# A change to a kernel

A Trainium2 kernel in raw Bass. Each change is traced through the code before it is run; then its result is given, and at the end why.

## The inputs

From the reference program:

~~~python
D_MODEL = 1024
BATCH = 1
SEQ = 512
DEPTH = 2
CHUNK = 64
Q_BLOCK = 128
N_MIXERS = 2
N_MLA_LAYERS = (DEPTH + 1) // 2
N_GDN_LAYERS = DEPTH // 2
MLA_HEADS = D_MODEL // 128
MLA_NOPE = 128
MLA_ROPE = 64
MLA_V = 128
MLA_Q_LORA = 3 * D_MODEL // 8
MLA_KV_LORA = D_MODEL // 4
ROPE_THETA = 10000.0
GDN_HEADS = D_MODEL // 128
GDN_DK = 128
GDN_DV = 128
GDN_CONV = 4
D_FF = 4 * D_MODEL
NORM_EPS = 1e-6
MAX_POS_OFFSET = 65536
kernel_name = 'hybrid_mla_gdn_sandwich_adaln'
~~~

The reference program's inputs, by name, type and shape:

~~~text
x: float32 [1, 512, 1024]
c: float32 [1, 1024]
positions: int32 [1, 512]
ada_w: float32 [2, 1024, 6144]
ada_b: float32 [2, 6144]
sandwich_g: float32 [2, 4, 1024]
mla_w_in: float32 [1, 1024, 704]
mla_q_norm_g: float32 [1, 384]
mla_kv_norm_g: float32 [1, 256]
mla_w_uq: float32 [1, 384, 1536]
mla_w_ukv: float32 [1, 256, 2048]
mla_w_o: float32 [1, 1024, 1024]
gdn_w_in: float32 [1, 1024, 4112]
gdn_conv_w: float32 [1, 4, 3072]
gdn_a_log: float32 [1, 8]
gdn_dt_bias: float32 [1, 8]
gdn_out_norm_g: float32 [1, 128]
gdn_w_o: float32 [1, 1024, 1024]
ffn_w1: float32 [2, 1024, 4096]
ffn_w2: float32 [2, 4096, 1024]
~~~

## The kernel

This version passes the check below. Parts that the changes do not touch are left out, as marked.

~~~python
from contextlib import ExitStack
import numpy as np
import concourse.bass as bass
from concourse import mybir
F32 = mybir.dt.float32
F32R = mybir.dt.float32r
I32 = mybir.dt.int32
ALU = mybir.AluOpType
ACT = mybir.ActivationFunctionType
AX = mybir.AxisListType
P = 128
D = 1024
SEQ = 512
KD = D // P
TT = SEQ // P
HEADS = 8
# ... lines 17 to 22 left out
KQ = Q_LORA // P
# ... lines 24 to 26 left out
EPS = 1e-6
# ... lines 28 to 61 left out
def build(nc, a, out):
# ... lines 63 to 67 left out
    with root:
        sems = {}
        def sem(name):
            if name not in sems:
                sems[name] = root.enter_context(nc.semaphore(name))
            return sems[name]
        def sb(stack, name, shape, dt=F32, side="left"):
            return stack.enter_context(nc.sbuf_tensor(name, shape, dt, side=side))
        bank = [root.enter_context(nc.psum_tensor(f"bank{i}", [P, 512], F32)) for i in range(8)]
        sum_bank, mod_bank = bank[6], bank[7]
# ... lines 78 to 86 left out
        sq = [sb(root, f"sq{i}", [P, SEQ]) for i in range(2)]
# ... lines 88 to 92 left out
        def load_weights(sp, n, src, g=0):
# ... lines 94 to 96 left out
            for part in src if isinstance(src, list) else [src]:
                k, cols = part.shape[1:]
                dst = w_raw[n % 2][:, 0:size[n]].rearrange("p (k n) -> p k n", k=k)[:, :, at:at + cols]
                sp.dma_start(dst, part).then_inc(w_loaded[n % 2], 16)
# ... lines 101 to 162 left out
        def load_ada(sp, m, g=0):
# ... lines 164 to 166 left out
            slot = ada_slot(m)
# ... lines 168 to 173 left out
            sp.dma_start(ada_slots[slot], src).then_inc(ada_loaded[slot], 16)
# ... lines 175 to 183 left out
        def first_multiply(dve, d):
# ... lines 185 to 187 left out
            for k in range(1, KD):
                dve.wait_ge(ada_step, KD * d + k)
                dve.scalar_tensor_tensor(acc, ada_slots[ada_slot(m)][:, k], c_act[:, k:k + 1], acc,
                                         ALU.mult, ALU.add).then_inc(ada_step, 1)
# ... lines 192 to 198 left out
        def ada_first_finish(dve):
            dve.wait_ge(ada_reduced, len(ADA_SHARED))
            dve.wait_ge(ada_direct_done, N_DIRECT)
            dve.tensor_tensor(coef[:, 0, 0:2 * ADA_FIRST], mod_bank[:, 0:2 * ADA_FIRST],
                              vec[:, V_ADAB:V_ADAB + 2 * ADA_FIRST], ALU.add).then_inc(ada_done, ADA_FIRST)
        def ada_multiply(dve, m, g=0):
# ... lines 205 to 208 left out
            for k in range(1, KD):
                dve.wait_ge(ada_step, KD * (m - N_DIRECT) + k + KD * 8 * g)
                dve.scalar_tensor_tensor(acc, ada_raw[m % 2][:, k], c_act[:, k:k + 1], acc,
                                         ALU.mult, ALU.add).then_inc(ada_step, 1)
# ... lines 213 to 218 left out
        def ada_finish(dve, m, g=0):
            dve.wait_ge(ada_reduced, m + 1 - N_DIRECT + 8 * g)
            dve.reduce_sum(ada_sum[:], mod_bank[:, 0:2 * P].rearrange("p (i k) -> p i k", k=P), AX.X).then_inc(ada_summed, 1)
            dve.wait_ge(ada_summed, m + 1 - ADA_FIRST + 8 * g)
            dve.tensor_tensor(coef[:].rearrange("p l c -> p (l c)")[:, bass.ds(2 * m + 16 * g, 2)], ada_sum[:],
                              vec[:, bass.ds(V_ADAB + 2 * m + 16 * g, 2)], ALU.add).then_inc(ada_done, 1)
# ... lines 225 to 228 left out
        def square_tiles(act, src, n, name, b=0):
            for k in range(n):
                if k >= 2:
                    act.wait_ge(sem(name + "_summed"), n * b + k - 1)
                act.activation(sq[k % 2][:], src[:, k], ACT.Square).then_inc(sem(name + "_squared"), 1)
        def sum_tiles(pe, n, name, b=0, ps=None):
            for k in range(n):
                sum_tile(pe, k, n, name, b, ps or sum_bank)
        def sum_tile(pe, k, n, name, b, ps):
            pe.wait_ge(sem(name + "_squared"), n * b + k + 1)
            for t in range(TT):
                last = pe.matmul(ps[:, t:t + 1], sq[k % 2][:, P * t:P * t + P], ones[:, 0:1],
                                 start=k == 0 and t == 0, stop=k == n - 1, skip_group_check=True)
            last.then_inc(sem(name + "_summed"), 1)
        def root_of_mean(act, n, name, scale, b=0, ps=None):
            ps = ps or sum_bank
            act.wait_ge(sem(name + "_summed"), n * (b + 1))
            act.activation(rms_tok[:, 0:TT], ps[:, 0:TT], ACT.Sqrt, bias=bias_t[:, 0:1], scale=scale).then_inc(sem(name + "_root"), 1)
# ... lines 247 to 257 left out
        def scale_h(dve, b, inv_rms, hf, xr, h_hi, h_lo):
            for k in range(KD):
# ... lines 260 to 262 left out
                if k >= 1:
                    rest_h(dve, b, k - 1, hf, h_hi, h_lo)
            rest_h(dve, b, KD - 1, hf, h_hi, h_lo)
        def rest_h(dve, b, k, hf, h_hi, h_lo):
            dve.wait_ge(h_hi_ready, KD * b + k + 1)
            dve.tensor_tensor(h_lo[:, k], hf[k % 2][:], h_hi[:, k].bitcast(F32), ALU.subtract).then_inc(h_lo_ready, 1)
        def modulate_h(act, b, l, s, hf, xr, h_hi):
            fac, shift = section(l, s + 1), section(l, s)
            for k in range(KD):
# ... lines 272 to 274 left out
                act.activation(hf[k % 2][:], xr[k % 2][:], ACT.Identity, bias=shift[:, k:k + 1],
                               scale=fac[:, k:k + 1]).then_inc(hf_ready, 1)
                act.wait_ge(hf_ready, KD * b + k + 1)
                act.activation(h_hi[:, k], hf[k % 2][:], ACT.Copy).then_inc(h_hi_ready, 1)
        yr_ready, x_new, factors_ready = sem("yr_ready"), sem("x_new"), sem("factors_ready")
        ADDS = KD - 2
        def square_y(act, b, t, src):
# ... lines 282 to 293 stand in the diff
                    pe.wait_ge(sem(name + "_added"), ADDS * (b + 1))
                else:
                    pe.wait_ge(sem(name + "_squared"), KD * (b + 1))
                for t in range(TT):
                    last = pe.matmul(ps[:, t:t + 1], sq[part][:, P * t:P * t + P], ones[:, 0:1],
                                     start=part == 0 and t == 0, stop=part == 1, skip_group_check=True)
            last.then_inc(sem(name + "_summed"), 1)
        def edge_pe(pe, b, nxt):
# ... lines 302 to 311 stand in the diff
                round_weights(act, n_round)
                if beside:
# ... lines 314 to 324 stand in the diff
            g_fac = section(l, s)
            dve.tensor_tensor(g_fac, g_fac, gain(l, 1 if s == 2 else 3), ALU.mult).then_inc(factors_ready, 1)
            if nxt:
                nl, ns = nxt
                dve.scalar_tensor_tensor(section(nl, ns + 1), section(nl, ns + 1), 1.0,
                                         gain(nl, 0 if ns == 0 else 2), ALU.add, ALU.mult).then_inc(factors_ready, 1)
            dve.wait_ge(factors_ready, 1 + 2 * b + (2 if nxt else 1))
            inverse_of_root(dve, "edge_y", b)
            dve.wait_ge(sem("edge_y_spread"), b + 1)
            for k in range(KD + 1):
                if k < KD:
                    if k >= 2:
                        dve.wait_ge(x_new, KD * b + k - 1)
                    dve.scalar_tensor_tensor(xr[k % 2][:], y[:, k], g_fac[:, k:k + 1], sum_bank[:],
                                             ALU.mult, ALU.mult).then_inc(yr_ready, 1)
                if k:
                    dve.wait_ge(yr_ready, KD * b + k)
                    dve.tensor_tensor(x[:, k - 1], x[:, k - 1], xr[(k - 1) % 2][:], ALU.add).then_inc(x_new, 1)
            dve.wait_ge(x_new, KD * (b + 1))
            if nxt:
# ... lines 345 to 347 left out
                inverse_of_root(dve, "edge_x", b)
                dve.wait_ge(sem("edge_x_spread"), b + 1)
                scale_h(dve, b + 1, mod_bank, hf, xr, h_hi, h_lo)
# ... lines 351 to 373 left out
        hf = [y[:, i] for i in range(2)]
# ... lines 375 to 378 left out
        def rope_dve(dve, ps, dst, base, done):
# ... lines 380 to 387 left out
            dve.tensor_tensor(dst, t0, t1, ALU.add).then_inc(done, 1)
            dve.wait_ge(done, base + 7)
        with nc.Block() as block:
# ... lines 391 to 475 left out
            def _(act):
# ... lines 477 to 480 left out
                for k in range(KD):
# ... lines 482 to 486 left out
                    act.activation(sq[k % 2][:], x[:, k], ACT.Square).then_inc(sem("first_x_squared"), 1)
# ... lines 488 to 497 left out
                for n in range(N_IN, N_UQ):
                    for t in range(2 * n, min(2 * n + 2, KQ + KKV)):
# ... lines 500 to 502 left out
                        slot = sq[t % 2 if t < KQ else (t - KQ) % 2]
                        act.activation(slot[:], bank[t % 4][:], ACT.Square).then_inc(
# ... lines 505 to 515 left out
            def _(dve):
                dve.memset(bias_t[:, 0:1], EPS).then_inc(sem("eps_set"), 1)
                dve.memset(bias_t[:, 1:2], P * EPS).then_inc(sem("eps_set"), 1)
# ... lines 519 to 766 left out
        def out_projection_parts(name, n0, s_hi, s_lo, ada_at, edge, s_ready=None):
# ... lines 768 to 774 left out
            def op_pe(pe):
# ... lines 776 to 795 left out
                            ada_reduce(pe, m)
# ... lines 797 to 803 stand in the diff
                    for i in range(2):
                        t = 2 * (n - n0) + i
                        act.wait_ge(tile_done, tiles_to[n0] + t + 1)
                        square_y(act, edge, t, bank[t % 4][:])
# ... lines 808 to 816 left out
        def out_projection(name, n0, s_hi, s_lo, ada_at, edge):
            op_sp, op_pe, op_pool, op_act, op_dve = out_projection_parts(name, n0, s_hi, s_lo, ada_at, edge)
# ... lines 819 to 836 left out
        def mlp(name, l, n0, f_hi, f_lo, with_ada):
            edge = 2 * l
# ... lines 839 to 842 left out
            usq = [sb(u_stack, f"{name}_usq{i}", [P, SEQ], side="right") for i in range(2)]
# ... lines 844 to 854 left out
            with nc.Block() as block:
                @block.sync
                def _(sp):
                    def body(g, final):
                        for j in range(8):
# ... lines 860 to 862 left out
                            elif n0 + 24 + j + 2 < N_END:
# ... lines 864 to 868 left out
                def _(pe):
                    edge_pe(pe, edge, True)
                    def body(g, final):
                        for j in range(8):
# ... lines 873 to 875 left out
                            if j == 0:
                                for k in range(KD):
                                    pe.wait_ge(h_lo_ready, KD * (edge + 1) + k + 1)
# ... lines 879 to 902 left out
                                ada_reduce(pe, ADA_MLP + 7, g)
# ... lines 904 to 913 stand in the diff
                    def body(g, final):
                        for j in range(8):
                            for i in range(2 if j < 4 else 0):
# ... lines 917 to 922 left out
                                act.activation(u_hi[:, t], relu[t % 2][:], ACT.Square).then_inc(u_rounded, 1)
                            for t in range(2 * j - 8, 2 * j - 6) if final and j >= 4 else ():
                                act.wait_ge(y_added, y0 + 2 + 24 + t + 1)
                                square_y(act, edge + 1, t, y[:, t])
# ... lines 927 to 930 left out
                def _(dve):
                    if l:
                        dve.wait_ge(x_back, 16)
                    edge_dve(dve, edge, (l, 2), (l, 3), usq, relu, f_hi, f_lo, n0 + 1)
                    def body(g, final):
                        for j in range(8):
                            if has_ada(j, final):
                                ada_multiply(dve, ADA_MLP + j, g)
                            if j < 4:
                                for i in range(2):
                                    t = 2 * j + i
                                    dve.wait_ge(relu_done, u0 + t + 1 + 8 * g)
                                    dve.tensor_tensor(usq[t % 2][:], relu[t % 2][:], relu[t % 2][:],
# ... lines 944 to 946 left out
                                    dve.tensor_tensor(u_lo[:, t], usq[t % 2][:], u_hi[:, t].bitcast(F32),
# ... lines 948 to 950 left out
                            else:
                                for i in range(2):
# ... lines 953 to 955 left out
                                    dve.tensor_tensor(y[:, t - 8], y[:, t - 8], bank[4 + t % 2][:],
                                                      ALU.add).then_inc(y_added, 1)
# ... lines 958 to 965 left out
        N_TILES = 24
# ... lines 967 to 974 stand in the diff
        def over_tiles(v):
# ... lines 976 to 983 left out
        def gdn(h_hi, h_lo):
# ... lines 985 to 989 left out
            (g_, beta, g_cum, e_g, e_end, to_end, key_sq, key_ln, key_inv, g_key, kb_scale, ke_scale, q_eps, o_rms) = (
                sb(st, v, [P, TT, HEADS]) for v in (
                    "g_", "beta", "g_cum", "e_g", "e_end", "to_end", "key_sq", "key_ln", "key_inv", "g_key", "kb_scale",
                    "ke_scale", "q_eps", "o_rms"))
# ... lines 994 to 1004 left out
            hf, xr = [lt[:, i] for i in range(2)], [lt[:, 2 + i] for i in range(2)]
# ... lines 1006 to 1008 left out
            ba_f = inv[0:2 * HEADS, 7, :]
# ... lines 1010 to 1016 stand in the diff
            head_squared, head_summed = sem("head_squared"), sem("head_summed")
            norm_dve, norm_act = sem("norm_dve"), sem("norm_act")
            k_turned, k_used = sem("k_turned"), sem("k_used")
            gram, diff, gram_exp, masked, q_decayed, lt_ready, qk_ready, aq_ready = (
# ... lines 1021 to 1027 left out
            inv_zero, work_zero, w_ready, w_masked, step_ready, stepped = (
                sem("inv_" + v) for v in ("zeroed", "work_zero", "w_ready", "w_masked", "step_ready", "stepped"))
# ... lines 1030 to 1038 left out
            def flat32(v):
                return v.rearrange("p t h -> p (t h)")
            def group_of(v, g):
                return v[:, :, GROUP * g:GROUP * g + GROUP]
            def conv_dst(T):
                return kt[:, T] if T < FIRST_Q else q[:, T - FIRST_Q] if T < FIRST_V else v_conv[:, T % 2]
# ... lines 1045 to 1054 left out
            def square_of(v, m, i, j):
                v = v.rearrange("p (b s) -> p b s", s=2 * m * (BLOCK + 1))
                at = BLOCK * i + j
                return v[:, :, at:at + BLOCK * m].rearrange("p b (i w) -> p b i w", w=BLOCK)[:, :, :, 0:m]
            def gather_blocks(eng, g):
                eng.wait_ge(lt_ready, GROUP * g + GROUP)
                for b in range(8):
                    eng.dma_start(u_kept[g, b].rearrange("n (j i) -> j n i", i=BLOCK), diagonal(lt, g, b)).then_inc(
                        blocks_out[g], 16)
            with nc.Block() as block:
# ... lines 1065 to 1113 left out
                def _(pe):
# ... lines 1115 to 1127 left out
                    def sum_of(T):
                        pe.wait_ge(head_squared, T + 1)
                        if T == GROUP or T == FIRST_Q:
                            pe.wait_ge(norm_dve, 1 if T == GROUP else 5)
# ... lines 1132 to 1135 left out
                        last.then_inc(head_summed, 1)
                    def turn_k(h):
                        pe.wait_ge(conv_silu, h + 1)
                        pe.wait_ge(norm_dve, 4 if h < GROUP else 8)
# ... lines 1140 to 1148 left out
                    def gram_of(h):
                        pe.wait_ge(k_used, 2 * h + 1)
                        if h:
                            pe.wait_ge(gram_exp, 2 * h - 1)
# ... lines 1153 to 1156 left out
                        for t in range(TT):
                            tok = slice(P * t, P * t + P)
                            last = pe.matmul(kk_bank[:, tok], kt[:, h, tok], kb[:, h, tok], start=True, stop=True)
                        last.then_inc(gram, 1)
                    def query_of(h):
                        pe.wait_ge(conv_silu, FIRST_Q + h + 1)
                        if h:
                            pe.wait_ge(aq_ready, h)
                        for t in range(TT):
                            tok = slice(P * t, P * t + P)
                            last = pe.matmul(qk_bank[:, tok], kt[:, h, tok], q[:, h, tok], start=True, stop=True)
                        last.then_inc(qk_ready, 1)
                    def turn_v(h):
                        pe.wait_ge(conv_silu, FIRST_V + h + 1)
# ... lines 1171 to 1173 left out
                            pe.wait_ge(k_used, 2 * HEADS)
                        for t in range(TT):
# ... lines 1176 to 1189 stand in the diff
                            for t in range(TT):
                                half = P // 2 * (TT * i + t)
                                tok = slice(P * t, P * t + P)
                                if l < 6:
                                    last = pe.matmul(packed(w_bank[:, half:half + P // 2], l), lt[:, h, tok],
                                                     halves(inv[:, h, tok], l, 0), start=True, stop=True)
                                else:
                                    first, second = slice(P * t, P * t + 64), slice(P * t + 64, P * t + P)
                                    last = pe.matmul(w_bank[64:P, half:half + 64], lt[0:64, h, second], inv[0:64, h, first],
                                                     start=True, stop=True)
# ... lines 1200 to 1214 stand in the diff
                            half = P // 2 * j
                            tok = slice(P * t, P * t + P)
                            w = work[:, 2 * u + i, tok]
                            if l == 4:
                                pe.matmul(packed(step_bank[:, half:half + P // 2], l), inv_t[:, h, tok],
                                          halves(w, l, 0), start=True, stop=True)
                            elif l == 5:
                                pe.matmul(step_bank[0:64, half:half + 32], inv_t[0:64, h, P * t:P * t + 64], w[0:64, 0:32],
                                          start=True, stop=True)
                            if l < 6:
                                last = pe.matmul(packed(step_t_bank[:, half:half + P // 2], l), w,
                                                 halves(inv_t[:, h, tok], l, 1), start=True, stop=True)
                            else:
                                last = pe.matmul(step_t_bank[0:64, half:half + 64], w[64:P, 0:64],
                                                 inv_t[64:P, h, P * t + 64:P * t + P], start=True, stop=True)
                        if part == 2:
# ... lines 1231 to 1241 left out
                    def new_values(t, g):
                        if t:
                            pe.wait_ge(r_ready, 2 * (t - 1) + g + 1)
                        else:
                            pe.wait_ge(stepped, 12)
# ... lines 1247 to 1254 left out
                    def outputs(t, g):
# ... lines 1256 to 1258 left out
                        else:
                            pe.wait_ge(aq_ready, HEADS)
# ... lines 1261 to 1277 left out
                    def sum_outputs(t, g):
                        pe.wait_ge(o_squared, 2 * t + g + 1)
                        if t == 0:
                            pe.wait_ge(norm_dve, 9)
# ... lines 1282 to 1296 left out
                    for T in range(2, SCAN_AT):
                        if 0 <= T - 3 < FIRST_V:
                            sum_of(T - 3)
                        if T == 6:
                            pe.wait_ge(gate_step, 12)
                            pe.matmul(bank[3][:, 0:32], const[:, C_TRI:C_TRI + P], flat32(g_[:]), start=True, stop=True)
                            pe.matmul(bank[3][:, 32:64], ones[:], flat32(g_[:]), start=True, stop=True).then_inc(gate_pe, 1)
# ... lines 1304 to 1371 left out
                    for h in range(HEADS):
                        if h == 0:
                            pe.wait_ge(state_ready, 6)
                        elif h < 3:
# ... lines 1376 to 1381 left out
                        last.then_inc(on_rows, 1)
# ... lines 1383 to 1389 stand in the diff
                        pool.memset(y16[:, 0:PITCH:BLOCK + 1], 1.0).then_inc(y_init, 1)
# ... lines 1391 to 1394 left out
                    for T in range(GRAM_AT, 26):
# ... lines 1396 to 1402 left out
                        if 0 <= h < HEADS:
# ... lines 1404 to 1410 stand in the diff
                            pool.wait_ge(aq_ready, GROUP * (g + 1))
# ... lines 1412 to 1416 left out
                        for g in range(2):
                            if LEVEL_AT[g] - 1 <= T < LEVEL_AT[g] + 2:
                                at = 3 * g + T - LEVEL_AT[g] + 1
# ... lines 1420 to 1424 left out
                    for h in range(HEADS):
                        pool.wait_ge(z_done, h + 1)
                        pool.wait_ge(o_kept, 4 + h // GROUP + 1)
                        part = slice(0, P * (TT - 1))
                        pool.tensor_tensor(vb[:, h, part], vb[:, h, part], z[:, h, part], ALU.mult).then_inc(oz_ready, 1)
                    op_pool(pool)
                @block.scalar
                def _(act):
                    def first_tap(T):
                        act.wait_ge(tile_done, tile0 + T + 1)
                        if T >= FIRST_V + 2:
                            act.wait_ge(v_turned_, T - FIRST_V - 1)
# ... lines 1437 to 1441 left out
                    def square(T):
                        act.wait_ge(conv_silu, T + 1)
                        if T >= 2:
                            act.wait_ge(head_summed, T - 1)
                        act.activation(sq[T % 2][:], conv_dst(T), ACT.Square).then_inc(head_squared, 1)
                    def key_norm(g):
                        act.wait_ge(norm_dve, 4 * g + 1)
# ... lines 1449 to 1451 left out
                    def decays(h):
                        act.wait_ge(diff, h + 1)
                        act.activation(inv_t[:, h], grow_bank[:], ACT.Exp).then_inc(gram_exp, 1)
                        act.wait_ge(masked, h + 1)
                        act.activation(inv[:, h], inv[:, h], ACT.Exp).then_inc(gram_exp, 1)
# ... lines 1457 to 1464 left out
                    edge_act(act, 1, (1, 0), hf, xr, h_hi, n0 + 1, round_ba)
# ... lines 1466 to 1473 stand in the diff
                        if T < FIRST_Z:
# ... lines 1475 to 1477 left out
                        if T:
# ... lines 1479 to 1484 stand in the diff
                            act.activation(head_in[:, 0], head_in[:, 0], ACT.Exp).then_inc(gate_act, 1)
# ... lines 1486 to 1504 left out
                    def square_outputs(t, g):
# ... lines 1506 to 1508 left out
                        act.activation(sq[g][:], o_bank[g][:], ACT.Square).then_inc(o_squared, 1)
# ... lines 1510 to 1512 left out
                    for t in range(TT):
# ... lines 1514 to 1519 left out
                        elif t == 1:
                            silu_z(3)
                            round_weights(act, n0 + 15)
                        elif t == 2:
# ... lines 1524 to 1537 left out
                def _(dve):
# ... lines 1539 to 1544 left out
                    def convolve(T):
                        dve.wait_ge(conv_first, T + 1)
                        dst, ps = conv_dst(T), tile_bank(T)
                        for j in range(1, CONV):
                            if j > 1:
                                dve.wait_ge(conv_step, 3 * T + j - 1)
                            dve.scalar_tensor_tensor(dst[:, j:], ps[:, 0:SEQ - j], conv_tap(T, CONV - 1 - j), dst[:, j:],
                                                     ALU.mult, ALU.add).then_inc(conv_step, 1)
                    def key_squares(g):
                        dve.wait_ge(head_summed, GROUP * (g + 1))
                        ps = norm_bank[:, 0:32].rearrange("p (t h) -> p t h", h=HEADS)
                        dve.tensor_scalar(group_of(key_sq, g), group_of(ps, g), EPS, None, ALU.add).then_inc(norm_dve, 1)
                    def key_scales(g):
                        dve.wait_ge(norm_act, 2 * g + 2)
                        dve.wait_ge(gate_act, 9)
                        dve.scalar_tensor_tensor(group_of(g_key, g), group_of(key_ln, g), 0.5, group_of(g_cum, g),
                                                 ALU.mult, ALU.add).then_inc(norm_dve, 1)
                        dve.scalar_tensor_tensor(group_of(kb_scale, g), group_of(beta, g), -1.0, group_of(key_inv, g),
                                                 ALU.mult, ALU.mult).then_inc(norm_dve, 1)
                        dve.tensor_tensor(group_of(ke_scale, g), group_of(to_end, g), group_of(key_inv, g),
                                          ALU.mult).then_inc(norm_dve, 1)
# ... lines 1566 to 1572 left out
                    def differences(h):
                        dve.wait_ge(gram, 2 * h + 1)
                        dve.wait_ge(norm_dve, 2 if h < GROUP else 6)
                        dve.tensor_tensor(tiles4(inv[:, h]), tiles4(grow_bank[:]), over_cols(g_key[:, :, h]),
                                          ALU.subtract).then_inc(diff, 1)
                    def decayed_keys(h):
                        dve.wait_ge(gram_exp, 2 * h + 2)
                        dve.wait_ge(gram, 2 * h + 2)
                        dve.tensor_tensor(lt[:, h], inv[:, h], kk_bank[:], ALU.mult).then_inc(lt_ready, 1)
# ... lines 1582 to 1588 stand in the diff
                            ins.then_inc(block_step, 1)
                            done[0] += 1
                            dve.wait_ge(block_step, done[0])
                        return step
                    def invert_to_four(g):
# ... lines 1594 to 1597 left out
                        step(dve.tensor_copy(square_of(y, 1, 0, 1), square_of(u, 1, 0, 1)))
                        prod2 = t16[:, 0:16].rearrange("p (b i j) -> p b i j", b=4, i=2)
                        more2 = t16[:, 16:32].rearrange("p (b i j) -> p b i j", b=4, i=2)
                        for left, right, out in ((square_of(u, 2, 0, 2), square_of(y, 2, 2, 2), prod2),
                                                 (square_of(y, 2, 0, 0), prod2, square_of(y, 2, 0, 2))):
                            a_, b_ = ([left[:, :, :, k:k + 1].to_broadcast([P, 4, 2, 2]),
                                       right[:, :, k:k + 1, :].to_broadcast([P, 4, 2, 2])] for k in range(2))
# ... lines 1605 to 1617 stand in the diff
                                                       right[:, b].rearrange("p k j -> p j k").unsqueeze(1).to_broadcast(
                                                           [P, m, m, m]), ALU.mult))
                                step(dve.reduce_sum(out[:, b], t, AX.X))
# ... lines 1621 to 1629 stand in the diff
                    def scale_values(h):
                        dve.wait_ge(v_turned_, h + 1)
                        if h == 0:
# ... lines 1633 to 1639 stand in the diff
                        if l == 6:
                            w = work[64:P, 2 * u:2 * u + 2].rearrange("p i (t c) -> p (i t) c", t=TT)[:, :, 0:64]
                            dve.tensor_copy(w, w_bank[64:P, :].rearrange("p (n c) -> p n c", c=64)).then_inc(w_masked, 1)
# ... lines 1643 to 1646 left out
                        mask = const[:, C_MASK + half * (l - 4):C_MASK + half * (l - 3)].rearrange("p (b m) -> p b m", m=m)
                        dve.tensor_tensor(w[:, :, :, 0, :], w_bank[:].rearrange("p (i b m) -> p i b m", i=8, m=m),
# ... lines 1649 to 1654 stand in the diff
                        if l == 4:
                            part = halves(both, l, 0)
                            dve.tensor_tensor(part, part, packed(step_bank[:], l), ALU.add)
                        elif l == 5:
                            part = both[0:64].rearrange("p (n c) -> p n c", c=P)[:, :, 0:32]
                            dve.tensor_tensor(part, part, step_bank[0:64, :].rearrange("p (n c) -> p n c", c=64)[:, :, 0:32], ALU.add)
                        if l < 6:
                            part = halves(both_t, l, 1)
                            dve.tensor_tensor(part, part, packed(step_t_bank[:], l), ALU.add).then_inc(stepped, 1)
                        else:
                            part = both_t[0:64].rearrange("p (n c) -> p n c", c=P)[:, :, 64:P]
                            dve.tensor_copy(part, step_t_bank[0:64, :].rearrange("p (n c) -> p n c", c=64)).then_inc(stepped, 1)
                    edge_dve(dve, 1, (0, 5), (1, 0), hf, xr, h_hi, h_lo, n0 + 1, rest_ba)
                    for T in range(FIRST_Z + 1):
                        at = -1
                        for g in range(2):
                            if LEVEL_AT[g] <= T + 1 < LEVEL_AT[g] + 3:
                                at = 3 * g + T + 1 - LEVEL_AT[g]
                        if 0 <= T - GRAM_AT < HEADS:
# ... lines 1674 to 1679 stand in the diff
                            step(dve.tensor_tensor(t_, ba[:, :, HEADS:], bias, ALU.add), 2)
                            step(dve.scalar_tensor_tensor(abs_, t_, -1.0, t_, ALU.mult, ALU.max), 3)
                            step(dve.tensor_scalar(t_, t_, 0.0, None, ALU.max), 4)
                        if T == 5:
                            dve.wait_ge(gate_pe, 3)
                            step(dve.tensor_copy(flat32(g_cum[:]), bank[3][:, 0:32]), 13)
                            step(dve.tensor_copy(flat32(e_end[:]), bank[3][:, 32:64]), 14)
# ... lines 1687 to 1697 left out
                            add_steps(at, 0)
                            add_steps(at, 1)
# ... lines 1700 to 1706 stand in the diff
                            dve.wait_ge(gate_act, 5)
                            step(dve.tensor_scalar(u_, e_, 1.0, None, ALU.add), 5)
                            step(dve.scalar_tensor_tensor(e_, u_, -1.0, e_, ALU.add, ALU.subtract), 6)
                        if T == 3:
# ... lines 1711 to 1714 left out
                            step(dve.tensor_tensor(t_, t_, ln_, ALU.add), 10)
# ... lines 1716 to 1720 left out
                            key_scales((6, 10).index(T))
                        if 0 <= T + 1 - K_AT < HEADS:
# ... lines 1723 to 1732 stand in the diff
                        dve.wait_ge(ks_ready, 2 * (t - 1) + g + 1)
                        for i, h in enumerate(heads_of(g)):
                            last = dve.scalar_tensor_tensor(work[:, g, P * i:P * i + P], ks_bank[:, P * i:P * i + P],
                                                            e_g[:, t, h:h + 1], vb[:, h, P * t:P * t + P], ALU.mult, ALU.add)
                        last.then_inc(r_ready, 1)
                    def next_state(t, g):
# ... lines 1739 to 1743 left out
                        for i, h in enumerate(heads_of(g)):
                            last = dve.scalar_tensor_tensor(state[:, h], state[:, h], e_end[:, t, h:h + 1],
                                                            up_bank_[:, P * i:P * i + P], ALU.mult, ALU.add)
# ... lines 1747 to 1756 left out
                    for g in range(2):
                        dve.wait_ge(o_squared, 6 + g + 1)
                        dve.wait_ge(z_done, HEADS)
                        part = (slice(None), slice(GROUP * g, GROUP * g + GROUP), slice(P * (TT - 1), SEQ))
                        dve.scalar_tensor_tensor(vb[part], tiles4(o_bank[g][:]), vec[:, V_ON:V_ON + 1], z[part],
                                                 ALU.mult, ALU.mult).then_inc(o_kept, 1)
                    dve.wait_ge(o_summed, 2 * TT)
                    dve.scalar_tensor_tensor(flat32(o_rms[:]), norm_bank[:, 0:32], 1 / P, flat32(q_eps[:]), ALU.mult,
                                             ALU.add).then_inc(on_mean, 1)
# ... lines 1766 to 1847 left out
~~~

## The check

Each version is built for the chip and then run in the instruction-level simulator with its race detector on. The run must end, and the outputs must be finite and agree with the reference within bounds. A version can fail by a data race, a semaphore race, a deadlock, NaN or inf, wrong values, a read of memory that it has not written, or a refusal by the build. The simulator fills memory that was never written with NaN and refuses most reads of bytes that still belong to an earlier tile.

## Change 1, to the kernel above

~~~diff
--- before.py
+++ after.py
@@ -282,12 +282,12 @@
             if t >= 2:
                 act.wait_ge(sem("edge_y_added"), ADDS * b + t - 1)
             act.activation(sq[min(t, 1)][:], src, ACT.Square).then_inc(sem("edge_y_squared"), 1)
-        def add_squares(pool, name, b, slots):
+        def add_squares(pool, name, b):
             for k in range(1, KD - 1):
                 pool.wait_ge(sem(name + "_squared"), KD * b + k + 1)
                 if k >= 2:
                     pool.wait_ge(sem(name + "_added"), ADDS * b + k - 1)
-                pool.tensor_tensor(sq[0][:], sq[0][:], slots[(k - 1) % len(slots)][:], ALU.add).then_inc(sem(name + "_added"), 1)
+                pool.tensor_tensor(sq[0][:], sq[0][:], sq[1][:], ALU.add).then_inc(sem(name + "_added"), 1)
         def sum_added(pe, name, b, ps):
             for part in range(2):
                 if part == 0:
@@ -302,10 +302,8 @@
             sum_added(pe, "edge_y", b, sum_bank)
             spread(pe, "edge_y", b)
             if nxt:
-                sum_added(pe, "edge_x", b, mod_bank)
+                sum_tiles(pe, KD, "edge_x", b, mod_bank)
                 spread(pe, "edge_x", b, mod_bank)
-        def edge_pool(pool, b, hf):
-            add_squares(pool, "edge_x", b, (sq[1], hf[0]))
         def edge_act(act, b, nxt, hf, xr, h_hi, n_round=None, beside=None):
             root_of_mean(act, 1, "edge_y", 1 / D, b)
             if nxt:
@@ -314,11 +312,10 @@
                     beside()
                 for k in range(KD):
                     act.wait_ge(x_new, KD * b + k + 1)
-                    if k >= 3:
-                        act.wait_ge(sem("edge_x_added"), ADDS * b + k - 2)
-                    slot = sq[0] if k == 0 else (sq[1], hf[0])[(k - 1) % 2]
-                    act.activation(slot[:], x[:, k], ACT.Square).then_inc(sem("edge_x_squared"), 1)
-                root_of_mean(act, 1, "edge_x", 1 / D, b, mod_bank)
+                    if k >= 2:
+                        act.wait_ge(sem("edge_x_summed"), KD * b + k - 1)
+                    act.activation(sq[k % 2][:], x[:, k], ACT.Square).then_inc(sem("edge_x_squared"), 1)
+                root_of_mean(act, KD, "edge_x", 1 / D, b, mod_bank)
                 modulate_h(act, b + 1, *nxt, hf, xr, h_hi)
         def edge_dve(dve, b, gate, nxt, hf, xr, h_hi, h_lo, n_round=None, beside=None):
             l, s = gate
@@ -797,7 +794,7 @@
                 for m in ada_at[3]:
                     ada_reduce(pe, m)
             def op_pool(pool):
-                add_squares(pool, "edge_y", edge, (sq[1],))
+                add_squares(pool, "edge_y", edge)
             def op_act(act):
                 for n in range(n0, n0 + 4):
                     round_weights(act, n + 1)
@@ -904,10 +901,10 @@
                     groups(pe, body)
                 @block.gpsimd
                 def _(pool):
-                    edge_pool(pool, edge, usq)
+                    pool.wait_ge(yr_ready, KD * (edge + 1))
                     for i in range(2):
                         pool.memset(y[:, 4 * i:4 * i + 4], 0.0).then_inc(y_added, 1)
-                    add_squares(pool, "edge_y", edge + 1, (sq[1],))
+                    add_squares(pool, "edge_y", edge + 1)
                 @block.scalar
                 def _(act):
                     edge_act(act, edge, (l, 3), usq, relu, f_hi, n0 + 1)
@@ -967,8 +964,8 @@
         FIRST_Q, FIRST_V, FIRST_Z = 8, 16, 24
         GROUP = HEADS // 2
         K_AT, GRAM_AT, QUERY_AT, V_AT, SCAN_AT = 8, 9, 11, 19, 26
-        GATHER_AT, BLOCK_AT, LEVEL_AT = (12, 16), (15, 17), (19, 22)
-        PARTS_AT = ((13, 14, 15), (17, 17, 17))
+        GATHER_AT, BLOCK_AT, LEVEL_AT = (12, 16), (15, 20), (19, 22)
+        PARTS_AT = ((13, 14, 15, 15), (17, 17, 18, 19))
         BLOCK, PITCH = 16, 17 * 16
         def tiles4(v):
             return v.rearrange("p (t c) -> p t c", t=TT)
@@ -1010,7 +1007,7 @@
             w_ba = inv[:, 5, 0:KD * 2 * HEADS].rearrange("p (k n) -> p k n", n=2 * HEADS)
             k_bank, row_bank, norm_bank = bank[2], bank[3], bank[7]
             grow_bank, kk_bank, qk_bank = bank[4], bank[5], bank[6]
-            w_bank, step_bank, step_t_bank = bank[4], bank[5], bank[3]
+            w_banks, step_banks, step_t_banks = (bank[4], bank[6]), (bank[5], bank[6]), (bank[3], bank[7])
             ks_bank, vn_bank, up_bank_, o_bank = bank[2], bank[3], bank[4], (bank[5], bank[6])
             gate_in, gate_step, gate_act, gate_pe = sem("gate_in"), sem("gate_step"), sem("gate_act"), sem("gate_pe")
             conv_first, conv_step, conv_silu = sem("conv_first"), sem("conv_step"), sem("conv_silu")
@@ -1176,14 +1173,14 @@
                             last = pe.transpose(k_bank[:, P * t:P * t + P], v_conv[:, h % 2, P * t:P * t + P], ident)
                         last.then_inc(v_turned_, 1)
                     def off_blocks(s, u):
-                        g, l, at = s // 3, 4 + s % 3, 2 * s + u
-                        if at:
-                            pe.wait_ge(w_masked, at)
+                        g, l, at, w_bank = s // 3, 4 + s % 3, 2 * s + u, w_banks[u]
+                        if s:
+                            pe.wait_ge(stepped, at - 1)
+                        elif u == 0:
+                            pe.wait_ge(gram_exp, 2 * HEADS)
                         else:
-                            pe.wait_ge(gram_exp, 2 * HEADS)
-                        if s % 3:
-                            pe.wait_ge(stepped, at - 1)
-                        else:
+                            pe.wait_ge(aq_ready, HEADS)
+                        if s % 3 == 0:
                             pe.wait_ge(blocks_back[g], 16 * 16)
                         for i in range(2):
                             h = GROUP * g + 2 * u + i
@@ -1200,15 +1197,16 @@
                         last.then_inc(w_ready, 1)
                     def step_blocks(s, u, part):
                         g, l, at = s // 3, 4 + s % 3, 2 * s + u
+                        step_bank, step_t_bank = step_banks[u], step_t_banks[u]
                         if part == 0:
                             pe.wait_ge(w_masked, at + 1)
                             if l < 6:
                                 pe.wait_ge(work_zero, 4 * g + 2 * (l - 4) + u + 1)
-                            if at:
-                                pe.wait_ge(stepped, at)
-                            else:
+                            if at == 0:
                                 pe.wait_ge(lt_ready, HEADS)
                                 pe.wait_ge(k_used, 2 * HEADS)
+                            elif at == 1:
+                                pe.wait_ge(norm_dve, 9)
                         for j in range((0, 3, 6)[part], (3, 6, 8)[part]):
                             i, t = j // TT, j % TT
                             h = GROUP * g + 2 * u + i
@@ -1383,7 +1381,6 @@
                     op_pe(pe)
                 @block.gpsimd
                 def _(pool):
-                    edge_pool(pool, 1, hf)
                     def first_y():
                         pool.memset(y16[:], 0.0).then_inc(y_init, 1)
                         pool.wait_ge(y_init, 3 if filled else 1)
@@ -1404,7 +1401,7 @@
                             pool.wait_ge(gram_exp, 2 * h + 1)
                             pool.wait_ge(qk_ready, h + 1)
                             pool.tensor_tensor(q[:, h], q[:, h], inv_t[:, h], ALU.mult).then_inc(q_decayed, 1)
-                        if T in (BLOCK_AT[0], BLOCK_AT[1] + 2):
+                        if T in (BLOCK_AT[0], 19):
                             g = 0 if T == BLOCK_AT[0] else 1
                             pool.wait_ge(q_decayed, GROUP * (g + 1))
                             pool.memset(inv_t[:, GROUP * g:GROUP * g + GROUP], 0.0).then_inc(inv_zero, 1)
@@ -1466,8 +1463,6 @@
                     act.wait_ge(gate_pe, 1)
                     act.activation(ba_f, bank[3][0:2 * HEADS, :], ACT.Copy).then_inc(gate_act, 1)
                     for T in range(FIRST_Z + 1):
-                        if T == GATHER_AT[1]:
-                            gather_blocks(act, 1)
                         if T == 2:
                             act.wait_ge(gate_pe, 2)
                             act.activation(ba, bank[2][:, 0:TT * 2 * HEADS], ACT.Copy).then_inc(gate_act, 1)
@@ -1479,6 +1474,8 @@
                             silu(T - 1)
                         if 1 <= T <= FIRST_V:
                             square(T - 1)
+                        if T == GATHER_AT[1]:
+                            gather_blocks(act, 1)
                         if T == 2:
                             act.wait_ge(gate_step, 4)
                             act.activation(e_, abs_, ACT.Exp, scale=-1.0).then_inc(gate_act, 1)
@@ -1582,7 +1579,7 @@
                     def decayed_queries(h):
                         dve.wait_ge(qk_ready, h + 1)
                         dve.tensor_tensor(aq[:, h], inv[:, h], qk_bank[:], ALU.mult).then_inc(aq_ready, 1)
-                    BLOCK_STEPS = (7, 8, 4)
+                    BLOCK_STEPS = (7, 8, 2, 2)
                     def counted_block_steps(g, part):
                         done = [sum(BLOCK_STEPS) * g + sum(BLOCK_STEPS[:part])]
                         def step(ins):
@@ -1605,13 +1602,13 @@
                             step(dve.tensor_tensor(tmp16[:, 0:16].rearrange("p (b i j) -> p b i j", b=4, i=2), *a_, ALU.mult))
                             step(dve.tensor_tensor(more2, *b_, ALU.mult))
                             step(dve.tensor_tensor(out, tmp16[:, 0:16].rearrange("p (b i j) -> p b i j", b=4, i=2), more2, ALU.add))
-                    def join_blocks(g, part, m):
+                    def join_blocks(g, part, m, products):
                         step = counted_block_steps(g, part)
                         y, u = y16[:], u16
                         nb = BLOCK // (2 * m)
                         prod = t16[:, 0:nb * m * m].rearrange("p (b i j) -> p b i j", b=nb, i=m)
                         for left, right, out in ((square_of(u, m, 0, m), square_of(y, m, m, m), prod),
-                                                 (square_of(y, m, 0, 0), prod, square_of(y, m, 0, m))):
+                                                 (square_of(y, m, 0, 0), prod, square_of(y, m, 0, m)))[products]:
                             for b in range(nb):
                                 t = tmp16[:, m * m * m * b:m * m * m * (b + 1)].rearrange("p (i j k) -> p i j k", i=m, j=m)
                                 step(dve.tensor_tensor(t, left[:, b].unsqueeze(2).to_broadcast([P, m, m, m]),
@@ -1621,9 +1618,12 @@
                     def invert_part(g, part):
                         if part == 0:
                             invert_to_four(g)
+                        elif part == 1:
+                            join_blocks(g, 1, 4, slice(0, 2))
+                        elif part == 2:
+                            join_blocks(g, 2, 8, slice(0, 1))
                         else:
-                            join_blocks(g, part, 4 * part)
-                        if part == 2:
+                            join_blocks(g, 3, 8, slice(1, 2))
                             flat = y16[:, 0:BLOCK * BLOCK].rearrange("p (j i) -> p j i", i=BLOCK)
                             turned = u16[:, 0:BLOCK * BLOCK].rearrange("p (i j) -> p j i", i=BLOCK)
                             dve.tensor_copy(turned, flat).then_inc(block_done, 2)
@@ -1633,7 +1633,7 @@
                             dve.wait_ge(ke_out, 16 * HEADS)
                         dve.tensor_tensor(tiles4(vb[:, h]), tiles4(k_bank[:]), over_cols(beta[:, :, h]), ALU.mult).then_inc(v_scaled, 1)
                     def mask_off(s, u):
-                        l, at = 4 + s % 3, 2 * s + u
+                        l, at, w_bank = 4 + s % 3, 2 * s + u, w_banks[u]
                         dve.wait_ge(w_ready, at + 1)
                         if s:
                             dve.wait_ge(step_ready, at - 1)
@@ -1649,6 +1649,7 @@
                                           mask.unsqueeze(1).to_broadcast([P, 8, half // m, m]), ALU.mult).then_inc(w_masked, 1)
                     def add_steps(s, u):
                         g, l = s // 3, 4 + s % 3
+                        step_bank, step_t_bank = step_banks[u], step_t_banks[u]
                         dve.wait_ge(step_ready, 2 * s + u + 1)
                         h = GROUP * g + 2 * u
                         both, both_t = (v[:, h:h + 2].rearrange("p i c -> p (i c)") for v in (inv, inv_t))
@@ -1674,6 +1675,10 @@
                             decayed_keys(T - GRAM_AT)
                         if 0 <= T - QUERY_AT < HEADS:
                             decayed_queries(T - QUERY_AT)
+                        if T == 18:
+                            dve.wait_ge(head_summed, FIRST_V)
+                            dve.tensor_scalar(flat32(q_eps[:]), norm_bank[:, 32:64], P * EPS, P * EPS * EPS, ALU.mult,
+                                              ALU.add).then_inc(norm_dve, 1)
                         if T == 2:
                             dve.wait_ge(gate_act, 3)
                             bias = head_in[:, 1:2].to_broadcast([P, TT, HEADS])
@@ -1700,7 +1705,7 @@
                         if T % 2:
                             rest_weights(dve, n0 + T // 2 + 2)
                         for g in range(2):
-                            for part in range(3):
+                            for part in range(4):
                                 if T == PARTS_AT[g][part]:
                                     invert_part(g, part)
                         if T == 2:
@@ -1723,10 +1728,6 @@
                             scale_keys(T + 1 - K_AT)
                         if 0 <= T + 1 - GRAM_AT < HEADS:
                             differences(T + 1 - GRAM_AT)
-                        if T == 18:
-                            dve.wait_ge(head_summed, FIRST_V)
-                            dve.tensor_scalar(flat32(q_eps[:]), norm_bank[:, 32:64], P * EPS, P * EPS * EPS, ALU.mult,
-                                              ALU.add).then_inc(norm_dve, 1)
                     scale_values(HEADS - 1)
                     rest_weights(dve, n0 + 14)
                     def residual(t, g):
~~~

### Trace

1. Hunks in order:
 - `add_squares` loses `slots`, adding `sq[1]` into `sq[0]`.
 - `edge_pe` uses `sum_tiles(KD, "edge_x", b, mod_bank)`; `edge_pool` is gone.
 - `edge_act` squares into `sq[k % 2]`, waits `edge_x_summed`, and calls `root_of_mean` with n = KD.
 - `op_pool` drops the slots argument.
 - The MLP Pool body waits `yr_ready` before zeroing `y`.
 - `BLOCK_AT`, `PARTS_AT`: four parts, g = 1 later.
 - `w_banks` (4, 6), `step_banks` (5, 6), `step_t_banks` (3, 7), with new waits in `off_blocks` and `step_blocks`.
 - GDN Pool loses `edge_pool`; its `inv_t` zero trip is the literal 19.
 - `gather_blocks(act, 1)` moves after `square`.
 - `BLOCK_STEPS` (7, 8, 2, 2), `join_blocks` with `products`.
 - `mask_off` and `add_steps` pick banks by u; `q_eps` moves earlier in T = 18.

2. Edge sum, b = 0. ACT k = 0 waits `x_new` 1 and writes `sq[0]`; k = 1 writes `sq[1]`. k = 2 waits `edge_x_summed` 1, so PE has read tile 0 in `sq[0]`; k = 7 waits 6, tile 5 in `sq[1]`. `sum_tile` waits `edge_x_squared` k+1 and increments once per k. `root_of_mean` with n = 8 waits 8. For b = 1 the values are 8+k-1, 8+k+1 and 16; b = 2 continues from 16. Edges 0, 1, 2 have a next section, so totals stay contiguous. `add_squares` now serves only `edge_y`, whose `ADDS * b` counts are unchanged.

3. Does the first square overwrite `edge_y` data still being read? `x_new` follows DVE's wait on `edge_y_spread`, which follows the sum of `sq[0]` and `sq[1]`. No overwrite. The next writer of `sq` is ACT itself after waiting for all eight sums.

4. Does PE now write `mod_bank` too early? Its first matmul follows `edge_x_squared`, hence `x_new`, hence DVE's earlier reads of that bank in queue order. The first has `start` at k = 0, t = 0; columns 1 to 3 find clear bits and overwrite, as the Trainium skill (PSUM) states for `first_mm`. Later k accumulate. ACT reads after all eight; no other access is printed between them.

5. The MLP Pool memset of `y`: the removed `edge_pool` had held it behind `edge_x_squared`. The new wait is `yr_ready` 8·(edge+1), and DVE increments it once per k as it reads `y[:, k]`. Edge 0 needs 8, edge 2 needs 24 with edges 0 and 1 complete. `hf` and `xr` here are `usq` and `relu`, not `y`. The memset is ordered.

6. GDN Pool: without `edge_pool`, `first_y` can run during edge 1. It writes `y16`. The allocation of `y16` and the call site of `first_y` are left out, so nothing printed shows a byte shared with edge 1. `hf` and `xr` live in `lt`; Pool's later work waits `q_decayed`, `gram_exp` and similar. This stays an unproved risk.

7. Block steps: `invert_to_four` makes 1 + 2·3 = 7 steps. m = 4 has nb = 2, two products, two instructions each: 8. m = 8 has nb = 1: 2 for `slice(0, 1)` and 2 for `slice(1, 2)`. Total 19, as before, so group 1 starts at 19. Part 3 starts its count at 7+8+2 = 17, and part 2 already waited 17, covering `prod` in `t16[:, 0:64]`. Between T = 18 and 19 no printed line writes `t16`. The tuple is fully evaluated before slicing, and both entries are valid.

8. Is group 1 back in time? Its last part is at DVE T = 19, `BLOCK_AT[1]` is 20, and group 1's levels start at 22 (DVE trip 21). PE still waits `blocks_back[g]` for s = 3, so a late transfer stalls and does not race. The queue issuing that transfer and its neighbouring loads are left out. Group 0 already puts part and transfer both at 15, a tighter pairing.

9. Bank 4 (u = 0) and bank 6 (u = 1) for w. s = 0, u = 0 waits `gram_exp` 16, which frees `grow_bank`. s = 0, u = 1 waits `aq_ready` 8, so DVE has read all of `qk_bank`. For s = 1, u = 0, at = 2: `stepped` 1, which is `add_steps(0, 0)`. For u = 1, at = 3: `stepped` 2. For s = 3: 5 and 6; for s = 5, u = 1, at = 11: 10. Each is the previous step of the same u, so the banks are free, and within a group `inv` too; for s = 3 `inv` rests on the `blocks_back[g]` wait.

10. Bank 6 is both w and step for u = 1. Can `step_blocks` overwrite w before it is masked? It waits `w_masked` at+1, which DVE raises on the instruction that reads w. The next `off_blocks(s+1, 1)` waits `stepped` 2s+2; on s%3 = 0 the read of `step_bank` precedes, on DVE, the incrementing read of `step_t_bank`. The Trainium skill (PSUM) says that VectorE's queue is strict FIFO and that an increment attached to an engine instruction fires on its completion; here the concern is a read finishing. Level 5 reads rows 0:64, columns 0:32 of each 64, exactly the matmul's target.

11. `step_blocks` lost `stepped >= at`. Banks 5 and 3 belong to u = 0 only, bank 7 to u = 1. Reuse is covered through `w_masked` at+1, then `w_ready`, then `off_blocks` having waited `stepped` at-1. `at == 0` keeps `lt_ready` and `k_used`. `at == 1` waits `norm_dve` 9: 4 per key group makes 8, and `q_eps` is the ninth. Bank 7's sums are therefore read first. Final scan sums follow `stepped` 12 through new values and outputs.

12. Does the wait for 9 cycle? Level s = 0 on DVE is trip T = 18 (T+1 = 19), where `add_steps(0, 1)` needs `step_ready` 2, which needs `norm_dve` 9. The moved `q_eps` now stands before the level work in that trip. Its wait, `head_summed` 16, comes from `sum_of(15)`, first in PE trip 18; `square(15)` is ACT trip 16. The cycle that the old position would give is absent.

13. `gather_blocks(act, 1)` needs `lt_ready` 8, from DVE trip 16. Its new place lets `silu(15)` and `square(15)` go first, which removes their dependency on `lt_ready` 8 and puts the gather behind their waits instead. The Pool zero trip is 19 either way (17+2 before). `mask_off` keeps its `step_ready` at-1 guard on `work`, which has separate slots 2u+i.

14. No fault follows from printed lines. The riskiest new access is the u = 1 step into bank 7, closed by `pe.wait_ge(norm_dve, 9)` with `q_eps` moved ahead. Residual doubt sits in unseen lines for `y16` and the block transfer queue. The forecast is that the version passes.

Verdict before the run: it passes the check (chance of passing: 82 in 100).

### Result

The version passed the check. It also gave the right result on a Trainium2 chip.

## Why change 1 passed

A near version deadlocked:

~~~text
DeadlockException: Deadlock detected!
simulate(): machine quiescent with 51 timeline(s) still parked — deadlock:
  core 0 I-5820: parked on SemWait { wait: SyncWait { sync_type: semaphore, id: 103, ant_name: Some("w_lo_ready"), wait_mode: sem_ge_imm, wait_value: Some(57), wait_reg: None }, receive_overhead_ns: 0 }
  core 0 I-6848: parked on SemWait { wait: SyncWait { sync_type: semaphore, id: 194, ant_name: Some("norm_dve"), wait_mode: sem_ge_imm, wait_value: Some(9), wait_reg: None }, receive_overhead_ns: 29 }
[cut]
~~~

From that version to this one:

~~~diff
--- before.py
+++ after.py
@@ -1676,4 +1676,8 @@
                         if 0 <= T - QUERY_AT < HEADS:
                             decayed_queries(T - QUERY_AT)
+                        if T == 18:
+                            dve.wait_ge(head_summed, FIRST_V)
+                            dve.tensor_scalar(flat32(q_eps[:]), norm_bank[:, 32:64], P * EPS, P * EPS * EPS, ALU.mult,
+                                              ALU.add).then_inc(norm_dve, 1)
                         if T == 2:
                             dve.wait_ge(gate_act, 3)
@@ -1725,8 +1729,4 @@
                         if 0 <= T + 1 - GRAM_AT < HEADS:
                             differences(T + 1 - GRAM_AT)
-                        if T == 18:
-                            dve.wait_ge(head_summed, FIRST_V)
-                            dve.tensor_scalar(flat32(q_eps[:]), norm_bank[:, 32:64], P * EPS, P * EPS * EPS, ALU.mult,
-                                              ALU.add).then_inc(norm_dve, 1)
                     scale_values(HEADS - 1)
                     rest_weights(dve, n0 + 14)
~~~

The easiest place to break is bank 7. It is `norm_bank`, whose columns 32:64 feed `q_eps`, and the change also makes it `step_t_banks[1]`. PE therefore waits `pe.wait_ge(norm_dve, 9)` at `at == 1` before overwriting it. Each `key_squares`/`key_scales` pair adds 1 + 3, so two groups give 8 and only the `q_eps` instruction gives the ninth.

That guard must not depend on work waiting behind it. In DVE trip T = 18, `T + 1` is 19 = `LEVEL_AT[0]`, so `at` is 0 and `add_steps(0, 1)` waits `step_ready` 2. PE's u = 1 step must supply this, after `norm_dve` 9. The moved block issues `q_eps` first. Its own wait, `head_summed` 16, is met by `sum_of(15)`, which starts PE's trip 18 and needs nothing from the level work.

The near version differs only in keeping `q_eps` at the end of trip 18. DVE then waits for PE's step while PE waits for DVE's ninth increment. The message shows I-6848 parked on `norm_dve` 9, which matches that PE wait. DVE's park is in the cut part, so its `step_ready` wait is likely, not shown. I-5820 on `w_lo_ready` 57 is likely a consumer starved by stopped DVE work. The deciding rule, that waits on in-order queues must not form a cycle, is read from the code and agrees with the message.

The trace in hindsight. The forecast was right. Step 12 decided it, with step 11's count of nine: it found the cycle of the old position before the near run showed it. 

Step 12 relied on the `step_ready` increment, which is in left-out lines; the near run supports it. Steps 6 and 8 left `y16` and the block transfers open on left-out lines. The simulator pass settles them for the checker, and the separate chip run gave the right result. Neither shows which hidden lines order them.

To carry over. When a reused PSUM bank gets a new wait on its last reader's increment, list what the reader's engine waits for before that increment. None of it may need the instruction that the new wait holds.
